# A change to a kernel

A Trainium2 kernel in raw Bass for eight cores. Each change is traced through the code before it is run; then its result is given, and at the end why.

## The inputs

From the reference program:

~~~python
D_MODEL = 1024
BATCH = 4
SEQ = 4096
DEPTH = 2
DEC_BATCH = 32
DEC_SEQ = 32
PAST_LEN = 4096
CHUNK = 64
N_MIXERS = 2
N_ATTN_LAYERS = (DEPTH + 1) // 2
N_GMLP_LAYERS = DEPTH // 2
HEAD_DIM = 64
N_HEADS = D_MODEL // HEAD_DIM
N_KV_HEADS = 4
GQA_GROUP = N_HEADS // N_KV_HEADS
WINDOW = 128
WIN_CHUNKS = WINDOW // CHUNK
QKV_DIM = (N_HEADS + 2 * N_KV_HEADS) * HEAD_DIM
GMLP_CHUNK = 128
GMLP_HALF = 3 * D_MODEL
GMLP_GROUPS = 8
GMLP_GROUP_DIM = GMLP_HALF // GMLP_GROUPS
D_FF = 4 * D_MODEL
PLE_DIM = 256
EPS = 1e-6
NEG_INF = -1e30
kernel_name = 'hybrid_swa_sink_gmlp_stream_step'
def setup_inputs(seed: int = 0) -> dict:
    key = jax.random.key(seed)
    ks = jax.random.split(key, 24)
    f32 = jnp.float32
    nrm = lambda k, shape, scale: jax.random.normal(k, shape, f32) * scale
    win_rows = min(WINDOW, PAST_LEN)
    return {
        'x_prompt': nrm(ks[0], (BATCH, SEQ, D_MODEL), 1.0),
        'x_sample': nrm(ks[1], (DEC_BATCH, DEC_SEQ, D_MODEL), 1.0),
        'p_prompt': nrm(ks[2], (DEPTH, BATCH, SEQ, PLE_DIM), 1.0),
        'p_sample': nrm(ks[3], (DEPTH, DEC_BATCH, DEC_SEQ, PLE_DIM), 1.0),
        'cache_k': nrm(ks[4], (N_ATTN_LAYERS, DEC_BATCH, win_rows, N_KV_HEADS, HEAD_DIM), 1.0),
        'cache_v': nrm(ks[5], (N_ATTN_LAYERS, DEC_BATCH, win_rows, N_KV_HEADS, HEAD_DIM), 1.0),
        'g_mix': 1.0 + nrm(ks[6], (DEPTH, D_MODEL), 0.05),
        'g_ffn': 1.0 + nrm(ks[7], (DEPTH, D_MODEL), 0.05),
        'g_ple': 1.0 + nrm(ks[8], (DEPTH, D_MODEL), 0.05),
        'attn_w_qkv': nrm(ks[9], (N_ATTN_LAYERS, D_MODEL, QKV_DIM), D_MODEL ** -0.5),
        'attn_q_norm': 1.0 + nrm(ks[10], (N_ATTN_LAYERS, HEAD_DIM), 0.05),
        'attn_k_norm': 1.0 + nrm(ks[11], (N_ATTN_LAYERS, HEAD_DIM), 0.05),
        'attn_sinks': nrm(ks[12], (N_ATTN_LAYERS, N_HEADS), 1.0),
        'attn_w_o': nrm(ks[13], (N_ATTN_LAYERS, N_HEADS * HEAD_DIM, D_MODEL), (N_HEADS * HEAD_DIM) ** -0.5),
        'gmlp_w_uv': nrm(ks[14], (N_GMLP_LAYERS, D_MODEL, 2 * GMLP_HALF), D_MODEL ** -0.5),
        'gmlp_v_norm': 1.0 + nrm(ks[15], (N_GMLP_LAYERS, GMLP_HALF), 0.05),
        'gmlp_w_s': nrm(ks[16], (N_GMLP_LAYERS, GMLP_GROUPS, GMLP_CHUNK, GMLP_CHUNK), 0.5 * GMLP_CHUNK ** -0.5),
        'gmlp_b_s': 1.0 + nrm(ks[17], (N_GMLP_LAYERS, GMLP_GROUPS, GMLP_CHUNK), 0.02),
        'gmlp_w_out': nrm(ks[18], (N_GMLP_LAYERS, GMLP_HALF, D_MODEL), GMLP_HALF ** -0.5),
        'ffn_w1': nrm(ks[19], (DEPTH, D_MODEL, D_FF), D_MODEL ** -0.5),
        'ffn_w2': nrm(ks[20], (DEPTH, D_FF, D_MODEL), D_FF ** -0.5),
        'ple_w_proj': nrm(ks[21], (DEPTH, PLE_DIM, D_MODEL), PLE_DIM ** -0.5),
        'ple_w_gate': nrm(ks[22], (DEPTH, D_MODEL, D_MODEL), D_MODEL ** -0.5),
    }
~~~

## The kernel

This version passes the check below. Parts that the changes do not touch are left out, as marked.

~~~python
from contextlib import ExitStack
import numpy as np
import concourse.bass as bass
import concourse.mybir as mybir
from concourse.bass_utils import run_bass_kernel_spmd
F32 = mybir.dt.float32
BF16 = mybir.dt.bfloat16
AF = mybir.ActivationFunctionType
ALU = mybir.AluOpType
AX = mybir.AxisListType
EPS = 1e-6
N_HEADS = 16
SLOPES = [2.0 ** (-8.0 * (h + 1) / N_HEADS) for h in range(N_HEADS)]
NEG = -32768.0
NST = 2
TPS = 8
TP = TPS * 128
TMAX = TP + 128
NTOK = NST * TP + 128
NWB = 6
SLOT = 4096
AW = 73728 // 2
CN_G = 0
CN_QK = 48
CN_QS = 50
CN_SINK = 58
CN_VG = 74
CN_N = 98
GCOL = {"n0": 0, "nh": 0, "gn": 8, "fn0": 16, "fn1": 24, "pn0": 32, "pn1": 40}
def groups_of(st):
    return [(0, 512), (512, 512)] + ([(TP, 128)] if st == NST - 1 else [])
def tiles_of(t0, n):
    return range(t0 // 128, (t0 + n) // 128)
def norm_tail(st, ph, gi):
    out = [("nm", st, ph, gi), ("rs", st, ph, gi)]
    if not ph.startswith("fn"):
        out += [("ap", st, ph, gi, c) for c in range(8)]
    return out
def merged(*parts):
    live = [[list(p), float(t), 0.0] for p, t in parts]
    out = []
    while live:
        s = min(live, key=lambda x: x[2] / x[1])
        if not s[0]:
            live.remove(s)
            continue
        steps, cost = s[0].pop(0)
        s[2] += cost
        out += steps
    return out
def flat(bundles):
    return [s for steps, _ in bundles for s in steps]
def qkv_bundles(st, gi, n, halo=False):
    out, wait = [], []
    chunks = [("kp", st, gi, p) for p in range(2)]
    tiles = [0] if halo else list(tiles_of(*groups_of(st)[gi]))
    cost = 8 * max(n, 128)
    for c in chunks:
        out.append(([c + (0,)] + wait + [c + (1,)], cost))
        wait = [("hb",) + c]
    for t in tiles:
        out.append(([("vp", st, gi, t)] + wait, 8 * 256))
        wait = []
    if not halo:
        for c in range(8):
            q = ("qp", st, gi, c)
            out.append(([q + (0,)] + wait + [q + (1,)], cost))
            wait = [("hb",) + q]
    out.append((wait, 0))
    return out
def rest_norm_bundles(st):
    out = []
    todo = ([("nh", "h")] if st == 0 else []) + [("n0", gi) for gi in range(1, len(groups_of(st)))]
    for ph, gi in todo:
        for c in range(8):
            out.append(([("sq", st, ph, gi, c)], 1024))
        out += [([], 1024), (norm_tail(st, ph, gi), 0)]
    return out
def attn_bundles(st, tiles):
    units = [(t, g) for t in tiles for g in range(4)]
    out = []
    for i in range(len(units) + 3):
        if i < len(units):
            for half in range(2):
                out.append(([("sc", st) + units[i] + (half,)], 1024))
        if 2 <= i < len(units) + 2:
            out.append(([("pv", st) + units[i - 2]], 1024))
        if i >= 3 and units[i - 3][1] == 3:
            out.append(([("tr", st, units[i - 3][0])], 1024))
    return out
def sample_bundles(st):
    out = []
    for g in range(4):
        for kt in range(5):
            out.append(([("ss", st, g, kt)], 1024))
        out.append(([("spv", st, g)], 2560))
    out.append(([("tr", st, TPS)], 1024))
    return out
def wo_bundles(st, gi, n):
    out = []
    for dc in range(8):
        steps = [("wo", st, gi, dc), ("cp", st, "fn0", gi, dc), ("sq", st, "fn0", gi, dc)]
        out.append((steps, 8 * max(n, 128)))
    out.append((norm_tail(st, "fn0", gi), 0))
    return out
def blocks8(kind, st, tag, ph, ng):
    seq = [(dc, gi) for dc in range(6) for gi in range(ng)] + [(dc, gi) for gi in range(ng) for dc in (6, 7)]
    out, wait = [], []
    for dc, gi in seq:
        out.append((kind, st) + tag + (dc, gi))
        out += wait
        if kind == "wx":
            out.append(("cp", st, ph, gi, dc))
        out.append(("sq", st, ph, gi, dc))
        wait = norm_tail(st, ph, gi) if dc == 7 else []
    return out, wait
def ffn_steps(st, l, wait):
    ng = len(groups_of(st))
    out = []
    for f in range(32):
        for gi in range(ng):
            out.append(("w1", st, l, f, gi))
            out += wait
            wait = []
    more, wait = blocks8("w2", st, (l,), "pn%d" % l, ng)
    return out + more, wait
def ple_bundles(st, l, gi, n, wait):
    out = []
    for dc in range(8):
        steps = [("pg", st, l, gi, dc)]
        if dc == 1 or (dc == 0 and n < 512):
            steps += wait
            wait = []
        if l == 0 and dc >= 1:
            steps.append(("sq", st, "gn", gi, dc - 1))
        out.append((steps, 10 * max(n, 128)))
    wait = []
    if l == 0:
        wait = [("sq", st, "gn", gi, 7)] + norm_tail(st, "gn", gi)
    return out, wait
def gmlp_steps(st, wait):
    grp = groups_of(st)
    ng = len(grp)
    out = []
    for gi in range(ng):
        for j in range(2):
            for i, t in enumerate(tiles_of(*grp[gi])):
                out.append(("vv", st, gi, j, t))
                if wait and i == 1:
                    out += wait
                    wait = []
    for j in range(2, 8):
        for gi in range(ng):
            out += [("vv", st, gi, j, t) for t in tiles_of(*grp[gi])]
    out += [("rv", st, gi) for gi in range(ng)]
    queue = []
    for g in range(8):
        for j in range(3):
            for gi in range(ng):
                out.append(("uu", st, g, j, gi))
                queue.append(("sp", st, g, j, gi))
                if len(queue) > 6:
                    out.append(queue.pop(0))
    out += queue
    more, wait = blocks8("wx", st, (), "fn1", ng)
    return out + more, wait
def stage_order(st):
    last = st == NST - 1
    grp = groups_of(st)
    ng = len(grp)
    out = [("begin", st)]
    if st == 0:
        for c in range(8):
            out.append(("sq", 0, "n0", 0, c))
        out += norm_tail(0, "n0", 0)
    out += merged((qkv_bundles(st, 0, 512), 65536 + 8192), (rest_norm_bundles(st), 9500 * (ng - 1)))
    if st == 0:
        out += flat(qkv_bundles(0, "h", 128, halo=True))
    rest = [b for gi in range(1, ng) for b in qkv_bundles(st, gi, grp[gi][1])]
    out += merged((attn_bundles(st, range(0, 4)), 58000), (rest, 74000 * (1.25 if last else 1)))
    out += merged((attn_bundles(st, range(4, 8)), 58000), (wo_bundles(st, 0, 512), 33000))
    if not last:
        out.append(("halo", st))
        out += flat(wo_bundles(st, 1, 512))[:-2]
    else:
        out += merged((sample_bundles(st), 31000), (wo_bundles(st, 1, 512), 33000))
        out += flat(wo_bundles(st, 2, 128))[:-2]
    steps, wait = ffn_steps(st, 0, norm_tail(st, "fn0", ng - 1))
    out += steps
    for gi in range(ng):
        bundles, wait = ple_bundles(st, 0, gi, grp[gi][1], wait)
        out += flat(bundles)
    steps, wait = gmlp_steps(st, wait)
    out += steps
    steps, wait = ffn_steps(st, 1, wait)
    out += steps
    for gi in range(ng):
        bundles, wait = ple_bundles(st, 1, gi, grp[gi][1], wait)
        if not last and gi == 1:
            pre = [([("sq", 1, "n0", 0, c)], 1500) for c in range(8)]
            pre.append((norm_tail(1, "n0", 0), 1500))
            out += merged((bundles, 41000), (pre, 24000))
        else:
            out += flat(bundles)
    return out
ORDER = [s for st in range(NST) for s in stage_order(st)]
class Count:
    def __init__(self):
        self.n = 0
        self.at = {}
    def mark(self, key):
        self.n += 1
        self.at[key] = self.n
    def __getitem__(self, key):
        return self.at[key]
WBLOCKS = []
# ... lines 217 to 226 left out
WIDX = {b: i for i, b in enumerate(WBLOCKS)}
def weights_of(s):
    k, st = s[0], s[1]
# ... lines 230 to 248 left out
BANK = {}
FULL = {}
STAT = Count()
SQ = Count()
RING = {}
RINGREL = {}
SU = Count()
ACCREL = {}
RS = Count()
AP = Count()
NA = Count()
RH = Count()
AD = Count()
ADREL = {}
HID = Count()
H = Count()
PU = {}
PUREL = {}
PR = Count()
US = Count()
SSQ = Count()
RVD = Count()
RVA = Count()
GN = Count()
VG = Count()
WLAST = {}
def tabulate():
# ... lines 276 to 278 left out
    def take(key, banks, name=None):
        name = name or tuple(banks)
        i = ring.get(name, 0)
        ring[name] = i + 1
        b = banks[i % len(banks)]
        used[b] += 1
        BANK[key] = (b, used[b])
        if key[0] not in ("rs", "hb"):
            filled[b] += 1
            FULL[key] = filled[b]
# ... lines 289 to 293 left out
    for s in ORDER:
        k, st = s[0], s[1]
        if k == "begin":
            pool = [0, 1, 2]
        elif k == "sq":
# ... lines 299 to 302 left out
            else:
                SU.mark(s)
                nring += 1
                RING[s] = nring
                RINGREL[nring] = s if s[4] < 7 else ("nm",) + s[1:4]
            if s[4] == 7 and region[1]:
                user[region] = s
        elif k == "cp":
            NA.mark(s)
        elif k == "nm":
            bank = 5 if s[2] == "nh" else 3 if s[2] == "fn0" else 3 + s[3]
            take(("rs",) + s[1:4], [bank])
            STAT.mark(s)
        elif k == "rs":
            RS.mark(s)
        elif k == "ap":
            AP.mark(s)
            user[2 if s[3] == "h" else s[3], False] = s
        elif k in ("kp", "qp"):
# ... lines 322 to 343 left out
        elif k in ("pv", "spv"):
# ... lines 345 to 397 left out
UKEY = {n: s[1:] for s, n in US.at.items()}
def build_program():
    nc = bass.Bass("TRN2", target_bir_lowering=False)
    def din(name, shape):
        return nc.dram_tensor(name, list(shape), F32, kind="ExternalInput").ap()
    def dout(name, shape):
        return nc.dram_tensor(name, list(shape), F32, kind="ExternalOutput").ap()
# ... lines 405 to 412 left out
    vgd = din("vgd", [3072])
# ... lines 414 to 416 left out
    cbias = din("cbias", [128, 9, 128])
# ... lines 418 to 433 left out
    gvs = dout("gvs", [128, 3072])
    es = ExitStack()
    def sem(name):
        return es.enter_context(nc.semaphore(name))
    def sb(name, shape, dt):
        return es.enter_context(nc.sbuf_tensor(name, list(shape), dt))
# ... lines 440 to 443 left out
    adr = [sb(f"ad{i}", [128, 512], F32) for i in range(3)]
    tp = sb("tp", [128, 512], F32)
    tph = [tp[:, 256 * i:256 * i + 256].bitcast(BF16) for i in range(2)]
    rs_t = sb("rstd", [128, TMAX], F32)
    bias4 = sb("bias4", [128, 9, 128], BF16)
# ... lines 449 to 462 left out
    rsv_t = sb("rsv", [128, 9], F32)
    wring = [sb(f"wr{i}", [128, SLOT], BF16) for i in range(NWB)]
    arena = sb("arena", [128, AW], BF16)
    pb = [es.enter_context(nc.psum_tensor(f"pb{i}", [128, 512], F32)) for i in range(8)]
    def carve(lo, shape, dt):
        n = int(np.prod(shape))
        if dt == F32:
            ap = arena[:, lo // 2:lo // 2 + 2 * n].bitcast(F32)
            assert lo + 4 * n <= 2 * AW
        else:
            ap = arena[:, lo // 2:lo // 2 + n]
            assert lo + 2 * n <= 2 * AW
        if len(shape) == 2:
            ap = ap.rearrange("p (a b) -> p a b", a=shape[0])
        elif len(shape) == 3:
            ap = ap.rearrange("p (a b c) -> p a b c", a=shape[0], b=shape[1])
        return ap
# ... lines 480 to 494 left out
    SLB = 9 * 384 * 2
    gvn = [carve((j + 1) * SLB, [9, 384], BF16) for j in range(8)]
    prd = [carve(g * SLB, [3, TMAX], BF16) for g in range(8)]
    gvall = carve(SLB, [8, 9 * 384], BF16)
    uring = [carve(9 * SLB + i * 1024, [512], BF16) for i in range(8)]
    vgr = [carve(9 * SLB + 8192 + i * 1536, [384], F32) for i in range(2)]
    full = [sem(f"full{b}") for b in range(8)]
    ev = [sem(f"evicted{b}") for b in range(8)]
    stat = sem("stat_mm")
    sqs = sem("square")
    sus = sem("square_summed")
    rss = sem("rstd_set")
    aps = sem("norm_applied")
    nas = sem("h_copied")
    rhs_ = sem("head_rstd")
# ... lines 510 to 523 left out
    vgs = sem("gv_out")
    nvst = sem("v_staged")
    kvi = sem("kv_cleared")
    wl = [sem(f"w_loaded{i}") for i in range(NWB)]
    xl = [[sem(f"x_loaded{gi}_{c}") for c in range(8)] for gi in range(3)]
# ... lines 529 to 531 left out
    cnl = sem("cn_loaded")
    hhl = sem("halo_x_loaded")
    bl = sem("bias_loaded")
    pl = sem("p_loaded")
    wsl = sem("spatial_loaded")
    kcl = sem("cache_loaded")
    vgl = [sem(f"vg_loaded{i}") for i in range(2)]
    gst = [sem(f"gv_stored{i}") for i in range(2)]
    outs = sem("small_stored")
    N_INI = 9
    def span_all(st):
        return TP + (128 if st == NST - 1 else 0)
    P_LOADS = {(0, 0): 16, (0, 1): 32, (1, 0): 48, (1, 1): 64}
    def xcount(st, gi):
        return 16 * (st + 1) if gi < 2 else 16
    def wslot(name, st):
        i = WIDX[name, st]
        return i % NWB, 16 * (i // NWB + 1)
    def wview(name, st, a, b):
        return wring[WIDX[name, st] % NWB][:, 0:a * b].rearrange("p (c f) -> p c f", c=a)
    def hview(s, c):
        _, st, ph, gi = s[:4]
        t0, n = (0, 128) if gi == "h" else groups_of(st)[gi]
        if ph == "nh":
            return hTh[:, c, :]
        if ph == "n0" and st == 1 and gi == 0:
            return xp[:, c, :]
        return hT[:, c, t0:t0 + n]
    def rsview(ph, gi, t0, n):
        return rs_t[:, TP:TP + 128] if ph == "nh" else rs_t[:, t0:t0 + n]
    def accview(st, ph, gi):
        if ph.startswith("pn"):
            return adr[gi][:] if gi < 2 else acc2
        t0, n = (TP, 128) if gi == "h" else groups_of(st)[gi]
        return rs_t[:, t0:t0 + n]
    def span(st, gi):
        return (0, 128) if gi == "h" else groups_of(st)[gi]
    def kjob(st, t, g):
        if t < 0:
            return ("kp", 0, "h", g // 2)
        return ("kp", st, next(i for i, x in enumerate(groups_of(st)) if t in tiles_of(*x)), g // 2)
    def vjob(st, t):
        if t < 0:
            return ("vp", 0, "h", 0)
        return ("vp", st, next(i for i, x in enumerate(groups_of(st)) if t in tiles_of(*x)), t)
    def gi_of(st, t):
        return next(i for i, x in enumerate(groups_of(st)) if t in tiles_of(*x))
    def kv_of(st, t, g):
        if t < 0:
            return khal[:, g, :], vhal[:, g, :]
        return kz[:, g, t * 128:(t + 1) * 128], va[:, t, g, :]
    def pe_program():
        pe = nc.tensor
        seen = set()
        def first(key):
            new = key not in seen
            seen.add(key)
            return new
        def weights(name, st, a, b):
            if first((name, st)):
                slot, value = wslot(name, st)
                pe.wait_ge(wl[slot], value)
            return wview(name, st, a, b)
        def bank(job):
            b, n = BANK[job]
            if n > 1:
                pe.wait_ge(ev[b], n - 1)
            return pb[b], full[b]
        def evicted(job):
            if first(("evicted", job)):
                b, n = BANK[job]
                pe.wait_ge(ev[b], n)
        def normed(st, ph, gi, c):
            if first(("ap", st, ph, gi, c)):
                pe.wait_ge(aps, AP["ap", st, ph, gi, c])
        def copied(st, ph, gi, c):
            if first(("cp", st, ph, gi, c)):
                pe.wait_ge(nas, NA["cp", st, ph, gi, c])
        pe.wait_ge(inis, N_INI)
        for s in ORDER:
            k, st = s[0], s[1]
            if k == "nm":
# ... lines 614 to 618 left out
                last = ("sq", st, ph, gi, 7)
                pe.wait_ge(sus, SU[last])
                pe.matmul(pb[b][:, 0:n], ones_d[:], sqr[(RING[last] - 1) % 3][:, 0:n], start=True, stop=True).then_inc(stat, 1)
            elif k in ("kp", "qp"):
                _, _, gi, c, half = s
# ... lines 624 to 651 left out
            elif k == "sc":
                _, _, t, g, half = s
                if st == 0 and t == 0:
                    if first("bias"):
                        pe.wait_ge(bl, 16)
                if first(("kv", st)):
                    pe.wait_ge(kvi, 3 * (st + 1))
# ... lines 659 to 808 left out
    def act_program():
        act = nc.scalar
        def square(key, src, n):
            i = RING[key]
            if i > 3:
                user = RINGREL[i - 3]
                if user[0] == "sq":
                    act.wait_ge(sus, SU[user])
                else:
                    act.wait_ge(stat, STAT[user])
            act.activation(sqr[(i - 1) % 3][:, 0:n], src, AF.Square).then_inc(sqs, 1)
        def ad_slot(key):
            i = AD[key]
            if i > 3:
                how, of = ADREL[i - 3]
                if how == "job":
                    b, n = BANK[of]
                    act.wait_ge(ev[b], n)
                elif how == "hid":
                    act.wait_ge(hids, HID[of])
                else:
                    act.wait_ge(hs, H[of])
            return adr[(i - 1) % 3]
# ... lines 832 to 834 left out
        for s in ORDER:
            k, st = s[0], s[1]
            if k == "sq":
# ... lines 838 to 843 left out
                elif ph == "n0":
                    act.wait_ge(xl[gi][c], xcount(st, gi))
                elif ph == "fn0":
                    b, use = BANK["wo", st, gi, c]
                    act.wait_ge(ev[b], use)
                elif ph == "fn1":
                    b, use = BANK["wx", st, c, gi]
                    act.wait_ge(ev[b], use)
                elif ph == "gn":
                    act.wait_ge(hs, H["pg", st, 0, gi, c])
                else:
                    act.wait_ge(hs, H["w2", st, int(ph[2]), c, gi])
                if c == 0:
                    if ph.startswith("pn"):
                        act.wait_ge(hids, HID["w1", st, int(ph[2]), 31, len(groups_of(st)) - 1])
                    user = ACCREL[s]
                    if user and user[0] == "ap":
                        act.wait_ge(aps, AP[user])
                    elif user and user[0] == "w2":
                        act.wait_ge(hs, H[user])
                    elif user:
# ... lines 865 to 875 left out
            elif k == "rs":
# ... lines 877 to 879 left out
                b, use = BANK[s]
                act.wait_ge(stat, STAT["nm", st, ph, gi])
                act.activation(r, pb[b][:, 0:n], AF.Ln, bias=epsb[:], scale=1.0).then_inc(ev[b], 1)
                act.wait_ge(ev[b], use)
                act.activation(r, r, AF.Exp, scale=(-1.0 if ph.startswith("fn") else -0.5)).then_inc(rss, 1)
            elif k in ("kp", "qp"):
                if s[4]:
                    b, _ = BANK[s[:4]]
                    n = span(st, s[2])[1]
                    act.wait_ge(full[b], FULL[s[:4]])
                    square(("hb",) + s[:4], pb[b][:, 0:n], n)
            elif k == "hb":
# ... lines 892 to 898 left out
            elif k == "vp":
                _, _, gi, t = s
                b, use = BANK[s]
                act.wait_ge(full[b], FULL[s])
                if gi != "h" and st == NST - 1 and t >= TPS - 1:
                    act.activation(stg[t - TPS + 1], pb[b][:, 0:256], AF.Copy).then_inc(nvst, 1)
                o = vhal[:, :, 0:64] if gi == "h" else va[:, t, :, 0:64]
                act.activation(o, pb[b][:, 0:256].rearrange("p (g d) -> p g d", g=4), AF.Copy).then_inc(ev[b], 1)
            elif k in ("sc", "ss"):
                b, use = BANK[s]
                slot, half = PU[s]
                if PUREL[s] is not None:
                    pvb, _ = BANK[PUREL[s]]
                    act.wait_ge(full[pvb], FULL[PUREL[s]])
                act.wait_ge(full[b], FULL[s])
                n = 256 if k == "sc" else 128
                for i in range(512 // n):
# ... lines 916 to 918 left out
            elif k == "w1":
                n = span(st, s[4])[1]
                b, use = BANK[s]
                r = ad_slot(s)
                act.wait_ge(full[b], FULL[s])
                act.activation(r[:, 0:n], pb[b][:, 0:n], AF.Relu).then_inc(ev[b], 1)
            elif k == "pg":
# ... lines 926 to 928 left out
                if s[3] == 0 and s[4] < 3 and (AD[s] - 1) % 3 < 2:
                    act.wait_ge(sus, SU["sq", st, "pn%d" % s[2], (AD[s] - 1) % 3, 7])
                act.wait_ge(full[b], FULL[s + ("g",)])
                act.activation(r[:, 0:n], pb[b][:, 0:n], AF.Sigmoid).then_inc(ev[b], 1)
            elif k == "vv":
                _, _, gi, j, t = s
                b, use = BANK[s]
                act.wait_ge(full[b], FULL[s])
                act.activation(gvn[j][:, t, :], pb[b][:, 0:384], AF.Gelu_apprx_tanh).then_inc(ev[b], 1)
            elif k == "rv":
                tl = tiles_of(*span(st, s[2]))
# ... lines 940 to 944 left out
            elif k == "uu":
# ... lines 946 to 948 left out
                if i > 8:
                    act.wait_ge(prs, PR[("sp",) + UKEY[i - 8]])
                act.wait_ge(full[b], FULL[s])
                act.activation(uring[(i - 1) % 8][:, 0:n], pb[b][:, 0:n], AF.Gelu_apprx_tanh).then_inc(ev[b], 1)
    def dve_program():
# ... lines 954 to 963 left out
        dve.wait_ge(pinis, 2)
        dve.tensor_copy(identb[:], adr[0][:, 0:128]).then_inc(inis, 1)
        dve.wait_ge(cnl, 16)
        dve.tensor_scalar(gq[:], cnt[:, CN_QS:CN_QS + 8], cnt[:, CN_QK:CN_QK + 1], None, ALU.mult).then_inc(inis, 1)
        dve.wait_ge(inis, N_INI)
        for s in ORDER:
# ... lines 970 to 979 left out
            elif k == "ap":
                _, _, ph, gi, c = s
                t0, n = span(st, gi)
                dve.wait_ge(rss, RS["rs", st, ph, gi])
                o = nTh[:, c, :] if ph == "nh" else nT[:, c, t0:t0 + n]
                g = GCOL[ph] + c
                dve.scalar_tensor_tensor(o, hview(s, c), cnt[:, g:g + 1], rsview(ph, gi, t0, n), ALU.mult, ALU.mult).then_inc(aps, 1)
            elif k == "hb":
                _, kind, sj, gi, p = s
# ... lines 989 to 993 left out
                if kind == "qp":
                    dve.scalar_tensor_tensor(qT[:, p, t0:t0 + n], x[:, 0:n], gq[:, p:p + 1], r[:, 0:n], ALU.mult, ALU.mult).then_inc(ev[b], 1)
                else:
                    if sj == NST - 1 and gi in (1, 2):
                        which, off = (1, 0) if gi == 2 else (0, n - 128)
                        dve.scalar_tensor_tensor(kf32[:, which, p, :], x[:, off:off + 128], cnt[:, CN_QK + 1:CN_QK + 2], r[:, off:off + 128], ALU.mult, ALU.mult).then_inc(kfs, 1)
                    for half in range(2):
                        lo, hi = 64 * half, 64 * half + 64
# ... lines 1002 to 1005 left out
            elif k in ("pv", "spv"):
# ... lines 1007 to 1011 left out
                if nrc == 0:
                    dve.wait_ge(esk, 1)
                dve.wait_ge(full[b], FULL[s])
                dve.tensor_tensor(rc[:], o3[:, :, 64], esink[:, 4 * g:4 * g + 4], ALU.add).then_inc(rcsem, 1)
                dve.wait_ge(rcsem, 2 * nrc + 1)
                dve.reciprocal(rc[:], rc[:]).then_inc(rcsem, 1)
                dve.wait_ge(rcsem, 2 * nrc + 2)
                dve.tensor_tensor(ot[:, g * 256:(g + 1) * 256].rearrange("p (h d) -> p h d", h=4), o3[:, :, 0:64], rc[:].unsqueeze(2).to_broadcast([128, 4, 64]), ALU.mult).then_inc(ev[b], 1)
                nrc += 1
            elif k == "tr":
                t = s[2]
                b, use = BANK[s]
                dve.wait_ge(full[b], FULL[s])
                dve.tensor_copy(qT[:, :, t * 128:(t + 1) * 128], pb[b][:].bitcast(BF16).rearrange("p (c q) -> p c q", c=8)).then_inc(ev[b], 1)
            elif k == "halo":
# ... lines 1027 to 1030 left out
                for i in range(2):
                    dve.tensor_tensor(WtT[:, i, :, :], wsf[:, i, :, :], trl.unsqueeze(1).to_broadcast([128, 8, 128]), ALU.mult).then_inc(setup2, 1)
            elif k in ("wo", "wx"):
                gi, dc = (s[2], s[3]) if k == "wo" else (s[3], s[2])
                t0, n = span(st, gi)
                b, use = BANK[s]
                dve.wait_ge(full[b], FULL[s])
                dve.tensor_tensor(hT[:, dc, t0:t0 + n], pb[b][:, 0:n], hT[:, dc, t0:t0 + n], ALU.add).then_inc(ev[b], 1)
            elif k == "w1":
                _, _, l, f, gi = s
                t0, n = span(st, gi)
                b, use = BANK[s]
                r = adr[(AD[s] - 1) % 3]
                if st == NST - 1 and l == 0 and f == 0:
                    dve.wait_ge(outs, 80)
                if st == NST - 1 and l == 1 and f == 0:
                    dve.wait_ge(gst[0], 64)
                    dve.wait_ge(gst[1], 64)
                if f == 0 and l == 0 and st == 0:
                    dve.wait_ge(setup2, 2)
                dve.wait_ge(ev[b], use)
                dve.tensor_tensor(hid[:, f, t0:t0 + n], r[:, 0:n], r[:, 0:n], ALU.mult).then_inc(hids, 1)
            elif k == "w2":
                _, _, l, dc, gi = s
                t0, n = span(st, gi)
                b, use = BANK[s]
                dve.wait_ge(rss, RS["rs", st, "fn%d" % l, gi])
                dve.wait_ge(full[b], FULL[s])
                if H[s] > 1:
                    dve.wait_ge(hs, H[s] - 1)
                dve.tensor_tensor(tp[:, 0:n], pb[b][:, 0:n], rs_t[:, t0:t0 + n], ALU.mult).then_inc(ev[b], 1)
                dve.wait_ge(ev[b], use)
                dve.tensor_tensor(hT[:, dc, t0:t0 + n], tp[:, 0:n], hT[:, dc, t0:t0 + n], ALU.add).then_inc(hs, 1)
            elif k == "pg":
# ... lines 1065 to 1069 left out
                dve.wait_ge(ev[bg], useg)
                dve.tensor_tensor(r[:, 0:n], pb[b][:, 0:n], r[:, 0:n], ALU.mult).then_inc(ev[b], 1)
                dve.wait_ge(ev[b], use)
                dve.tensor_tensor(hT[:, dc, t0:t0 + n], hT[:, dc, t0:t0 + n], r[:, 0:n], ALU.add).then_inc(hs, 1)
            elif k == "vv":
# ... lines 1075 to 1079 left out
                x = gvn[j][:, t, :]
                dve.scalar_tensor_tensor(tph[SSQ[s] % 2][:, 0:384], x, 1.0, x, ALU.mult, ALU.mult, accum_out=ssq_t[:, t * 8 + j:t * 8 + j + 1]).then_inc(ssqs, 1)
            elif k == "rv":
                tl = tiles_of(*span(st, s[2]))
                gi = s[2]
                for t in tl:
                    dve.wait_ge(ssqs, SSQ["vv", st, gi, 7, t])
                    dve.reduce_sum(rsv_t[:, t:t + 1], ssq_t[:, t * 8:(t + 1) * 8], axis=AX.X).then_inc(rvd, 1)
                dve.wait_ge(rva, RVA[s + ("exp",)])
                for t in tl:
                    if t == TPS:
                        for j in range(8):
                            dve.wait_ge(vgl[j % 2], 16 * (j // 2 + 1))
                            dve.scalar_tensor_tensor(vgr[j % 2], gvn[j][:, t, :], rsv_t[:, t:t + 1], vgr[j % 2], ALU.mult, ALU.mult).then_inc(vgs, 1)
                        dve.wait_ge(vgs, 8)
                    v = gvall[:, :, t * 384:(t + 1) * 384]
                    dve.tensor_scalar(v, v, rsv_t[:, t:t + 1], None, ALU.mult).then_inc(gns, 1)
            elif k == "sp":
                _, _, g, j, gi = s
                t0, n = span(st, gi)
                cc = 3 * g + j
                b, use = BANK[s]
                if PR[s] > 2:
                    dve.wait_ge(prs, PR[s] - 2)
                dve.wait_ge(full[b], FULL[s])
                sg = tph[PR[s] % 2]
                i = 32 if gi == 2 else 128
                x = pb[b][:, 0:n].rearrange("p (t i) -> p t i", i=i)
                bias = bbc[:, g * 128:g * 128 + i].unsqueeze(1).to_broadcast([128, n // i, i])
                dve.scalar_tensor_tensor(sg[:, 0:n].rearrange("p (t i) -> p t i", i=i), x, cnt[:, CN_VG + cc:CN_VG + cc + 1], bias, ALU.mult, ALU.add).then_inc(ev[b], 1)
                dve.wait_ge(ev[b], use)
                ub, un = BANK[("uu",) + s[1:]]
                dve.wait_ge(ev[ub], un)
                u = uring[(US[("uu",) + s[1:]] - 1) % 8]
                dve.tensor_tensor(prd[g][:, j, t0:t0 + n], u[:, 0:n], sg[:, 0:n], ALU.mult).then_inc(prs, 1)
    def pool_program():
        pool = nc.gpsimd
        pool.memset(adr[0][:, 0:128], 0.0).then_inc(pinis, 1)
        pool.wait_ge(pinis, 1)
        pool.affine_select(out=adr[0][:, 0:128], in_=adr[0][:, 0:128], pattern=[[-1, 128]], compare_op=ALU.not_equal, fill=1.0, base=0, channel_multiplier=1).then_inc(pinis, 1)
        source = {"wkv": w_kv, "wq0": w_q[0], "wq1": w_q[1], "wo0": w_o[0], "wo1": w_o[1]}
        for j in range(8):
            source.update({"v%d" % j: w_v[j], "u%d" % j: w_u[j], "x%d" % j: w_x[j]})
            for l in range(2):
                source.update({"a%d%d" % (l, j): w_1[l, j], "b%d%d" % (l, j): w_2[l, j]})
        for l in range(2):
            source.update({"p%d" % l: w_p[l], "g%d0" % l: w_g[l, 0], "g%d1" % l: w_g[l, 1]})
        def load_p(st, l):
            n = span_all(st)
            pool.dma_start(out=pT[:, :, 0:n], in_=pTd[l, :, :, st * TP:st * TP + n]).then_inc(pl, 16)
        def load_block(i):
            name, st = WBLOCKS[i]
            src = source[name]
            if i >= NWB:
                gone = WBLOCKS[i - NWB]
                b, _ = BANK[WLAST[gone]]
                pool.wait_ge(full[b], FULL[WLAST[gone]])
                if gone == ("g01", 0):
                    load_p(0, 1)
                elif gone == ("g11", 0):
                    load_p(1, 0)
                    pool.dma_start(out=kcz, in_=ckz.rearrange("p b g k -> p b (g k)")).then_inc(kcl, 16)
                    pool.wait_ge(kvi, 7)
                    for b4 in range(4):
                        pool.dma_start(out=vca[:, b4, :, 0:64], in_=cvv[:, b4, :, :]).then_inc(kcl, 16)
                elif gone == ("g01", 1):
                    load_p(1, 1)
            a, f = src.shape[1], src.shape[2]
            pool.dma_start(out=wview(name, st, a, f), in_=src).then_inc(wl[i % NWB], 16)
        for i in range(NWB):
            load_block(i)
        pool.dma_start(out=bias4[:], in_=cbias).then_inc(bl, 16)
        load_p(0, 0)
        after = {}
        for i in range(NWB, len(WBLOCKS)):
            job = WLAST[WBLOCKS[i - NWB]]
            after.setdefault(job[:-1] if job[0] == "pg" else job, []).append(i)
        for s in ORDER:
            if s[0] == "sq" and s[4] > 0:
                _, st, ph, gi, c = s
                n = span(st, gi)[1]
                x = sqr[(RING[s] - 1) % 3][:, 0:n]
                pool.wait_ge(sqs, SQ[s])
                if c > 1:
                    pool.wait_ge(sus, SU["sq", st, ph, gi, c - 1])
                pool.tensor_tensor(x if c == 7 else accview(st, ph, gi), accview(st, ph, gi), x, ALU.add).then_inc(sus, 1)
            job = s[:4] if s[0] == "qp" and s[4] else s
            for i in after.pop(job, []):
                load_block(i)
        assert not after
    def sp_program():
        sp = nc.sync
        def load_x(st, gi, c):
            t0, n = groups_of(1)[gi]
            sp.dma_start(out=hT[:, c, t0:t0 + n], in_=xT[:, c, st * TP + t0:st * TP + t0 + n]).then_inc(xl[gi][c], 16)
        sp.dma_start(out=cnt[:], in_=cn).then_inc(cnl, 16)
        for c in range(8):
            load_x(0, 0, c)
        sp.dma_start(out=hTh, in_=xhT).then_inc(hhl, 16)
        for c in range(8):
            load_x(0, 1, c)
        sp.dma_start(out=wsf, in_=wsT.rearrange("s p g i -> p s g i")).then_inc(wsl, 16)
        sp.dma_start(out=trl, in_=trilT).then_inc(wsl, 16)
        sp.dma_start(out=bbc[:], in_=bsd.partition_broadcast(128)).then_inc(wsl, 16)
        sp.dma_start(out=nks0, in_=ck[:, 32:128, :]).then_inc(outs, 16)
        sp.dma_start(out=nvs0, in_=cv[:, 32:128, :]).then_inc(outs, 16)
        for c in range(8):
            load_x(1, 2, c)
        for s in ORDER:
            k, st = s[0], s[1]
            if k == "vp" and s[2] != "h" and st == NST - 1 and s[3] >= TPS - 1:
                i = s[3] - TPS + 1
                sp.wait_ge(nvst, i + 1)
                sp.dma_start(out=nvs1 if i else nvp, in_=stg[i]).then_inc(outs, 16)
            elif k == "hb" and s[1:] == ("kp", NST - 1, 2, 1):
                sp.wait_ge(kfs, 4)
                sp.dma_start(out=nkT, in_=kf32).then_inc(outs, 16)
            elif k == "rv" and s[2] == 2:
                for j in range(10):
                    if j >= 2:
                        sp.wait_ge(vgs, j - 1)
                        sp.dma_start(out=gvs[:, (j - 2) * 384:(j - 1) * 384], in_=vgr[j % 2]).then_inc(gst[j % 2], 16)
                    if j < 8:
                        if j >= 2:
                            sp.wait_ge(gst[j % 2], 16 * (j // 2))
                        else:
                            b, _ = BANK["vv", st, 0, 0, 0]
                            sp.wait_ge(full[b], FULL["vv", st, 0, 0, 0])
                        sp.dma_start(out=vgr[j % 2], in_=vgd[j * 384:(j + 1) * 384].partition_broadcast(128)).then_inc(vgl[j % 2], 16)
            elif k == "w2" and s == ("w2", 0, 1, 7, 1):
                sp.wait_ge(hs, H[s])
                for c in range(8):
                    sp.dma_start(out=xp[:, c, :], in_=xT[:, c, TP:TP + 512]).then_inc(xpl[c], 16)
            elif k == "pg" and s[2] == 1:
                _, _, _, gi, dc = s
                t0, n = span(st, gi)
                sp.wait_ge(hs, H[s])
                sp.dma_start(out=yT[:, dc, st * TP + t0:st * TP + t0 + n], in_=hT[:, dc, t0:t0 + n]).then_inc(ys[gi][dc] if gi < 2 else ys2, 16)
                if st == 0 and dc == 7:
                    for c in range(8):
                        sp.wait_ge(ys[gi][c], 16)
                        load_x(1, gi, c)
        for gi in range(2):
            for c in range(8):
                sp.wait_ge(ys[gi][c], 32)
        sp.wait_ge(ys2, 128)
        sp.wait_ge(outs, 80)
        for i in range(2):
            sp.wait_ge(gst[i], 64)
    sp_program()
    pool_program()
    act_program()
    dve_program()
    pe_program()
    es.close()
# ... lines 1235 to 1243 left out
    cbias = np.stack([prev, own, prev0, own, s_own] + sc, axis=1).astype(np.float32)
# ... lines 1245 to 1250 left out
_PROG = {}
def make_in_maps(inp, n_cores):
# ... lines 1253 to 1257 left out
    def kblocks(w, cols):
        k, n = w.shape
        return np.ascontiguousarray(w.reshape(k // 128, 128, n // cols, cols).transpose(2, 1, 0, 3))
# ... lines 1261 to 1271 left out
    qk = np.stack([np.tile(f(inp["attn_q_norm"])[0], 2), np.tile(f(inp["attn_k_norm"])[0], 2)], 1)
    shared = dict(
        vgd=f(inp["gmlp_v_norm"])[0], wsT=wsT, bsd=f(inp["gmlp_b_s"])[0].reshape(-1),
# ... lines 1275 to 1313 left out
    gvs = np.zeros((1, 4 * n_cores, 32, 3072), np.float32)
# ... lines 1315 to 1329 left out
        gvs[0, s] = r["gvs"].reshape(4, 32, 3072)
    return (y_prompt, y_sample, nkp, nvp, nks, nvs, gvs)
def kernel(**inputs):
    n_cores = 8
    if "p" not in _PROG:
        _PROG["p"] = build_program()
    nc = _PROG["p"]
    in_maps = make_in_maps(inputs, n_cores)
    res = run_bass_kernel_spmd(nc, in_maps, core_ids=list(range(n_cores)))
    return assemble(res.results, n_cores)
~~~

## The check

Each version is built for the chip and then run in the instruction-level simulator with its race detector on. The run must end, and the outputs must be finite and agree with the reference within bounds. A version can fail by a data race, a semaphore race, a deadlock, NaN or inf, wrong values, a read of memory that it has not written, or a refusal by the build. The simulator fills memory that was never written with NaN and refuses most reads of bytes that still belong to an earlier tile.

## Change 1, to the kernel above

~~~diff
--- before.py
+++ after.py
@@ -31,11 +31,16 @@
     return [(0, 512), (512, 512)] + ([(TP, 128)] if st == NST - 1 else [])
 def tiles_of(t0, n):
     return range(t0 // 128, (t0 + n) // 128)
-def norm_tail(st, ph, gi):
-    out = [("nm", st, ph, gi), ("rs", st, ph, gi)]
+def norm_tail(st, ph, gi, lag=0):
+    out = [[] for _ in range(lag)] + [[("nm", st, ph, gi), ("rs", st, ph, gi)]]
     if not ph.startswith("fn"):
-        out += [("ap", st, ph, gi, c) for c in range(8)]
+        out += [[("ap", st, ph, gi, c), ("ap", st, ph, gi, c + 1)] for c in range(0, 8, 2)]
     return out
+def unslot(slots):
+    return [s for slot in slots for s in slot]
+def pairwise(x, y):
+    n = max(len(x), len(y))
+    return [(x[i] if i < len(x) else []) + (y[i] if i < len(y) else []) for i in range(n)]
 def merged(*parts):
     live = [[list(p), float(t), 0.0] for p, t in parts]
     out = []
@@ -68,14 +73,9 @@
             wait = [("hb",) + q]
     out.append((wait, 0))
     return out
-def rest_norm_bundles(st):
-    out = []
-    todo = ([("nh", "h")] if st == 0 else []) + [("n0", gi) for gi in range(1, len(groups_of(st)))]
-    for ph, gi in todo:
-        for c in range(8):
-            out.append(([("sq", st, ph, gi, c)], 1024))
-        out += [([], 1024), (norm_tail(st, ph, gi), 0)]
-    return out
+def rest_norm_bundles(st, ph, gi):
+    out = [([("sq", st, ph, gi, c)], 1024) for c in range(8)]
+    return out + [([], 2048)] + [(slot, 512) for slot in norm_tail(st, ph, gi)]
 def attn_bundles(st, tiles):
     units = [(t, g) for t in tiles for g in range(4)]
     out = []
@@ -96,13 +96,14 @@
         out.append(([("spv", st, g)], 2560))
     out.append(([("tr", st, TPS)], 1024))
     return out
-def wo_bundles(st, gi, n):
+def wo_bundles(st, gi, n, wait=()):
     out = []
     for dc in range(8):
         steps = [("wo", st, gi, dc), ("cp", st, "fn0", gi, dc), ("sq", st, "fn0", gi, dc)]
+        if dc == 1:
+            steps += wait
         out.append((steps, 8 * max(n, 128)))
-    out.append((norm_tail(st, "fn0", gi), 0))
-    return out
+    return out, unslot(norm_tail(st, "fn0", gi))
 def blocks8(kind, st, tag, ph, ng):
     seq = [(dc, gi) for dc in range(6) for gi in range(ng)] + [(dc, gi) for gi in range(ng) for dc in (6, 7)]
     out, wait = [], []
@@ -112,31 +113,37 @@
         if kind == "wx":
             out.append(("cp", st, ph, gi, dc))
         out.append(("sq", st, ph, gi, dc))
-        wait = norm_tail(st, ph, gi) if dc == 7 else []
-    return out, wait
+        wait = unslot(norm_tail(st, ph, gi)) if dc == 7 and gi == 0 else []
+    return out, [norm_tail(st, ph, gi, gi if ng == 3 else 1) for gi in range(1, ng)]
 def ffn_steps(st, l, wait):
     ng = len(groups_of(st))
     out = []
     for f in range(32):
         for gi in range(ng):
             out.append(("w1", st, l, f, gi))
-            out += wait
-            wait = []
-    more, wait = blocks8("w2", st, (l,), "pn%d" % l, ng)
-    return out + more, wait
+            out += wait.pop(0) if wait else []
+    more, tails = blocks8("w2", st, (l,), "pn%d" % l, ng)
+    return out + more, tails
 def ple_bundles(st, l, gi, n, wait):
     out = []
     for dc in range(8):
         steps = [("pg", st, l, gi, dc)]
-        if dc == 1 or (dc == 0 and n < 512):
-            steps += wait
-            wait = []
+        steps += wait.pop(0) if wait else []
         if l == 0 and dc >= 1:
             steps.append(("sq", st, "gn", gi, dc - 1))
+        if dc == 7:
+            steps += unslot(wait)
         out.append((steps, 10 * max(n, 128)))
-    wait = []
-    if l == 0:
-        wait = [("sq", st, "gn", gi, 7)] + norm_tail(st, "gn", gi)
+    return out, [[("sq", st, "gn", gi, 7)], []] + norm_tail(st, "gn", gi) if l == 0 else []
+def gate_bundles(st, l, tails):
+    grp = groups_of(st)
+    out, wait = [], tails[0]
+    late = []
+    if len(tails) > 1:
+        wait, late = pairwise(wait, tails[1][:3]), tails[1][3:]
+    for gi in range(len(grp)):
+        bundles, wait = ple_bundles(st, l, gi, grp[gi][1], pairwise(wait, late) if gi == 1 else wait)
+        out += [list(steps) for steps, _ in bundles]
     return out, wait
 def gmlp_steps(st, wait):
     grp = groups_of(st)
@@ -144,15 +151,16 @@
     out = []
     for gi in range(ng):
         for j in range(2):
-            for i, t in enumerate(tiles_of(*grp[gi])):
+            for t in tiles_of(*grp[gi]):
                 out.append(("vv", st, gi, j, t))
-                if wait and i == 1:
-                    out += wait
-                    wait = []
+                out += wait.pop(0) if wait else []
+    order = [2, 0, 1] if ng == 3 else [0, 1]
     for j in range(2, 8):
-        for gi in range(ng):
+        for gi in order:
             out += [("vv", st, gi, j, t) for t in tiles_of(*grp[gi])]
-    out += [("rv", st, gi) for gi in range(ng)]
+            if j == 7 and gi == 2:
+                out.append(("rv", st, gi))
+    out += [("rv", st, gi) for gi in range(2)]
     queue = []
     for g in range(8):
         for j in range(3):
@@ -162,47 +170,54 @@
                 if len(queue) > 6:
                     out.append(queue.pop(0))
     out += queue
-    more, wait = blocks8("wx", st, (), "fn1", ng)
-    return out + more, wait
+    more, tails = blocks8("wx", st, (), "fn1", ng)
+    return out + more, unslot_pairs(tails)
+def unslot_pairs(tails):
+    wait = []
+    for t in tails:
+        wait = pairwise(wait, t)
+    return wait
 def stage_order(st):
     last = st == NST - 1
     grp = groups_of(st)
     ng = len(grp)
     out = [("begin", st)]
     if st == 0:
-        for c in range(8):
-            out.append(("sq", 0, "n0", 0, c))
-        out += norm_tail(0, "n0", 0)
-    out += merged((qkv_bundles(st, 0, 512), 65536 + 8192), (rest_norm_bundles(st), 9500 * (ng - 1)))
-    if st == 0:
+        out += [("sq", 0, "n0", 0, c) for c in range(8)]
+        out += unslot(norm_tail(0, "n0", 0))
+        out += merged((qkv_bundles(0, 0, 512), 40960), (rest_norm_bundles(0, "nh", "h"), 12800))
         out += flat(qkv_bundles(0, "h", 128, halo=True))
-    rest = [b for gi in range(1, ng) for b in qkv_bundles(st, gi, grp[gi][1])]
+    else:
+        out += flat(qkv_bundles(st, 0, 512))
+    rest = []
+    for gi in range(1, ng):
+        rest += rest_norm_bundles(st, "n0", gi) + qkv_bundles(st, gi, grp[gi][1])
     out += merged((attn_bundles(st, range(0, 4)), 58000), (rest, 74000 * (1.25 if last else 1)))
-    out += merged((attn_bundles(st, range(4, 8)), 58000), (wo_bundles(st, 0, 512), 33000))
+    wo, wait = wo_bundles(st, 0, 512)
+    out += merged((attn_bundles(st, range(4, 8)), 58000), (wo, 33000))
+    wo, wait = wo_bundles(st, 1, 512, wait)
     if not last:
         out.append(("halo", st))
-        out += flat(wo_bundles(st, 1, 512))[:-2]
+        out += flat(wo)
     else:
-        out += merged((sample_bundles(st), 31000), (wo_bundles(st, 1, 512), 33000))
-        out += flat(wo_bundles(st, 2, 128))[:-2]
-    steps, wait = ffn_steps(st, 0, norm_tail(st, "fn0", ng - 1))
+        out += merged((sample_bundles(st), 31000), (wo, 33000))
+        wo, wait = wo_bundles(st, 2, 128, wait)
+        out += flat(wo)
+    steps, tails = ffn_steps(st, 0, [[], wait])
     out += steps
-    for gi in range(ng):
-        bundles, wait = ple_bundles(st, 0, gi, grp[gi][1], wait)
-        out += flat(bundles)
+    gates, wait = gate_bundles(st, 0, tails)
+    out += unslot(gates)
     steps, wait = gmlp_steps(st, wait)
     out += steps
-    steps, wait = ffn_steps(st, 1, wait)
+    steps, tails = ffn_steps(st, 1, wait)
     out += steps
-    for gi in range(ng):
-        bundles, wait = ple_bundles(st, 1, gi, grp[gi][1], wait)
-        if not last and gi == 1:
-            pre = [([("sq", 1, "n0", 0, c)], 1500) for c in range(8)]
-            pre.append((norm_tail(1, "n0", 0), 1500))
-            out += merged((bundles, 41000), (pre, 24000))
-        else:
-            out += flat(bundles)
-    return out
+    gates, _ = gate_bundles(st, 1, tails)
+    if not last:
+        for c in range(8):
+            gates[4 + c].append(("sq", 1, "n0", 0, c))
+        for i, slot in enumerate(norm_tail(1, "n0", 0)):
+            gates[(13, 14, 14, 15, 15)[i]] += slot
+    return out + unslot(gates)
 ORDER = [s for st in range(NST) for s in stage_order(st)]
 class Count:
     def __init__(self):
@@ -310,7 +325,7 @@
         elif k == "cp":
             NA.mark(s)
         elif k == "nm":
-            bank = 5 if s[2] == "nh" else 3 if s[2] == "fn0" else 3 + s[3]
+            bank = 5 if s[2] == "nh" else 3 if s[2] in ("n0", "fn0") else 3 + s[3]
             take(("rs",) + s[1:4], [bank])
             STAT.mark(s)
         elif k == "rs":
@@ -498,6 +513,7 @@
     gvall = carve(SLB, [8, 9 * 384], BF16)
     uring = [carve(9 * SLB + i * 1024, [512], BF16) for i in range(8)]
     vgr = [carve(9 * SLB + 8192 + i * 1536, [384], F32) for i in range(2)]
+    vgr += [a[:, 0:384] for a in adr] + [rs_t[:, 384 * i:384 * i + 384] for i in range(3)]
     full = [sem(f"full{b}") for b in range(8)]
     ev = [sem(f"evicted{b}") for b in range(8)]
     stat = sem("stat_mm")
@@ -535,8 +551,8 @@
     pl = sem("p_loaded")
     wsl = sem("spatial_loaded")
     kcl = sem("cache_loaded")
-    vgl = [sem(f"vg_loaded{i}") for i in range(2)]
-    gst = [sem(f"gv_stored{i}") for i in range(2)]
+    vgl = sem("vg_loaded")
+    gst = sem("gv_stored")
     outs = sem("small_stored")
     N_INI = 9
     def span_all(st):
@@ -854,6 +870,8 @@
                 else:
                     act.wait_ge(hs, H["w2", st, int(ph[2]), c, gi])
                 if c == 0:
+                    if ph == "fn1" and st == NST - 1:
+                        act.wait_ge(gst, 128)
                     if ph.startswith("pn"):
                         act.wait_ge(hids, HID["w1", st, int(ph[2]), 31, len(groups_of(st)) - 1])
                     user = ACCREL[s]
@@ -1044,8 +1062,7 @@
                 if st == NST - 1 and l == 0 and f == 0:
                     dve.wait_ge(outs, 80)
                 if st == NST - 1 and l == 1 and f == 0:
-                    dve.wait_ge(gst[0], 64)
-                    dve.wait_ge(gst[1], 64)
+                    dve.wait_ge(gst, 128)
                 if f == 0 and l == 0 and st == 0:
                     dve.wait_ge(setup2, 2)
                 dve.wait_ge(ev[b], use)
@@ -1088,9 +1105,9 @@
                 dve.wait_ge(rva, RVA[s + ("exp",)])
                 for t in tl:
                     if t == TPS:
+                        dve.wait_ge(vgl, 128)
                         for j in range(8):
-                            dve.wait_ge(vgl[j % 2], 16 * (j // 2 + 1))
-                            dve.scalar_tensor_tensor(vgr[j % 2], gvn[j][:, t, :], rsv_t[:, t:t + 1], vgr[j % 2], ALU.mult, ALU.mult).then_inc(vgs, 1)
+                            dve.scalar_tensor_tensor(vgr[j], gvn[j][:, t, :], rsv_t[:, t:t + 1], vgr[j], ALU.mult, ALU.mult).then_inc(vgs, 1)
                         dve.wait_ge(vgs, 8)
                     v = gvall[:, :, t * 384:(t + 1) * 384]
                     dve.tensor_scalar(v, v, rsv_t[:, t:t + 1], None, ALU.mult).then_inc(gns, 1)
@@ -1145,11 +1162,18 @@
                 elif gone == ("g01", 1):
                     load_p(1, 1)
             a, f = src.shape[1], src.shape[2]
+            if i == 0:
+                for c in range(4):
+                    pool.wait_ge(xl[0][c], 16)
+            if i == 3:
+                pool.dma_start(out=bias4[:], in_=cbias).then_inc(bl, 16)
+                for c in range(8):
+                    pool.wait_ge(xl[1][c], 16)
             pool.dma_start(out=wview(name, st, a, f), in_=src).then_inc(wl[i % NWB], 16)
+            if i == NWB - 1:
+                load_p(0, 0)
         for i in range(NWB):
             load_block(i)
-        pool.dma_start(out=bias4[:], in_=cbias).then_inc(bl, 16)
-        load_p(0, 0)
         after = {}
         for i in range(NWB, len(WBLOCKS)):
             job = WLAST[WBLOCKS[i - NWB]]
@@ -1175,9 +1199,13 @@
         sp.dma_start(out=cnt[:], in_=cn).then_inc(cnl, 16)
         for c in range(8):
             load_x(0, 0, c)
+        sp.wait_ge(wl[WIDX["wq0", 0]], 16)
         sp.dma_start(out=hTh, in_=xhT).then_inc(hhl, 16)
+        sp.wait_ge(wl[WIDX["wq1", 0]], 16)
         for c in range(8):
             load_x(0, 1, c)
+        for c in range(8):
+            sp.wait_ge(xl[1][c], 16)
         sp.dma_start(out=wsf, in_=wsT.rearrange("s p g i -> p s g i")).then_inc(wsl, 16)
         sp.dma_start(out=trl, in_=trilT).then_inc(wsl, 16)
         sp.dma_start(out=bbc[:], in_=bsd.partition_broadcast(128)).then_inc(wsl, 16)
@@ -1195,17 +1223,13 @@
                 sp.wait_ge(kfs, 4)
                 sp.dma_start(out=nkT, in_=kf32).then_inc(outs, 16)
             elif k == "rv" and s[2] == 2:
-                for j in range(10):
-                    if j >= 2:
-                        sp.wait_ge(vgs, j - 1)
-                        sp.dma_start(out=gvs[:, (j - 2) * 384:(j - 1) * 384], in_=vgr[j % 2]).then_inc(gst[j % 2], 16)
-                    if j < 8:
-                        if j >= 2:
-                            sp.wait_ge(gst[j % 2], 16 * (j // 2))
-                        else:
-                            b, _ = BANK["vv", st, 0, 0, 0]
-                            sp.wait_ge(full[b], FULL["vv", st, 0, 0, 0])
-                        sp.dma_start(out=vgr[j % 2], in_=vgd[j * 384:(j + 1) * 384].partition_broadcast(128)).then_inc(vgl[j % 2], 16)
+                for j in range(8):
+                    sp.wait_ge(vgs, j + 1)
+                    sp.dma_start(out=gvs[:, j * 384:(j + 1) * 384], in_=vgr[j]).then_inc(gst, 16)
+            elif k == "vv" and s == ("vv", NST - 1, 0, 2, 0):
+                sp.wait_ge(aps, AP["ap", st, "gn", 2, 7])
+                for j in range(8):
+                    sp.dma_start(out=vgr[j], in_=vgd[j * 384:(j + 1) * 384].partition_broadcast(128)).then_inc(vgl, 16)
             elif k == "w2" and s == ("w2", 0, 1, 7, 1):
                 sp.wait_ge(hs, H[s])
                 for c in range(8):
@@ -1224,8 +1248,7 @@
                 sp.wait_ge(ys[gi][c], 32)
         sp.wait_ge(ys2, 128)
         sp.wait_ge(outs, 80)
-        for i in range(2):
-            sp.wait_ge(gst[i], 64)
+        sp.wait_ge(gst, 128)
     sp_program()
     pool_program()
     act_program()
~~~

### Trace

1. Hunks in order.
- `norm_tail` returns slots with a `lag`; `unslot` and `pairwise` are new.
- `rest_norm_bundles` takes one norm.
- `wo_bundles` returns its tail. `blocks8` places only the gi 0 tail.
- `ffn_steps`, `ple_bundles`, `gate_bundles` and `gmlp_steps` spread tails and move `rv` gi 2 forward.
- `stage_order` puts the n0 norms into attention and spreads the stage 1 prefetch norm.
- The n0 `nm` moves to bank 3.
- `vgr` grows to eight views: two in arena, three in `adr`, three in `rs_t`.
- `vgl` and `gst` become single semaphores, with new waits on ACT, DVE and SP.
- Pool and SP startup DMAs gain waits.

2. Does every norm precede its reader in ORDER? With ng=2, `tails[0]` is `[], [nm,rs], ap01, ap23, ap45, ap67`: six slots after pg gi 0 dc 0..5, before pg gi 1. With ng=3, gi 1 has lag 1 and finishes at dc 5. For gi 2, `[], [], [nm,rs]` go in gi 0 and the four ap slots are `late`, paired into gi 1, before pg gi 2. The gn list `[sq7], [], [nm,rs], 4 ap` is seven slots in eight dc. The last one lands after the first seven vv of gi 0 (two j by four tiles is eight). In stage 0, vv gi 0 needs only gn gi 0, done during gi 1. The conditional in the `return` covers only the second tuple element, so l=1 returns `[]`. Everything is emitted.

3. Does an `ap` overwrite nT that PE still reads? The `ap` waits `rss`, which follows `stat` from `nm`. The tensor engine page of the Trainium skill says matmuls complete in program order. gn gi 0 `nm` sits in gi 1 slot 2, after all pg gi 0. Stage 1 n0 gi 0 `nm` sits in `gates[13]`, after pg gi 0 (0..7), and its ap steps follow in 14 and 15. For pn, `nm` follows every w1. The old readers have finished in each case.

4. Square ring of three: can ACT wait on a `nm` that PE cannot reach? `RINGREL` releases square 7 at its `nm`, so the third later ring square waits there.
- wo: gi 1 dc 0 goes to the accumulator; dc 1 is one ring square, then `nm`.
- pn with ng=3: after gi 1 square 7 come gi 2 squares 6 and 7; then `nm` gi 1 at dc 1 and `nm` gi 2 at dc 2, before gn square 1 of gi 0.
- First merge: nh steps are 1024/12800 = 0.08 and qp steps 0.1. Square 7 goes out at 0.56 with qkv at 0.6; the empty bundle brings nh to 0.80; `nm` follows qkv at 0.8 or, on a tie, 0.9. That is two or three qp squares between. A third does wait for `nm`, but its `hb` sits in the next qkv bundle, after `nm`. PE reaches `nm` needing only work ahead of that third square.
- In `rest`, squares, gap, nm and qkv are sequential.
No cycle on the printed lines.

5. Bank 3 for n0. `take` numbers uses in ORDER, and PE waits `ev[b]` at n-1. n0 gi 1 comes after the earlier qkv's last `hb`; n0 gi 2 comes after the final `(wait, 0)` of gi 1. fn0 already used bank 3 beside attention. The pools in `tabulate` are partly left out; the use counts follow ORDER in any case.

6. Accumulators on `rs_t`. n0 stage 1 gi 0 squares start at `gates[4]`, after ap pn1 gi 0 which sits in `blocks8`; `ACCREL` makes ACT wait that `ap`. gn gi 2 begins after `late` aps. pn accumulators in `adr[0]`, `adr[1]` keep their `sus` wait before pg reuses the slots; those squares still precede pg.

7. Are `adr` and `rs_t` free when SP loads `vgr`? At `("vv", 1, 0, 2, 0)` SP waits `aps` at `AP["ap",1,"gn",2,7]`, the last gn apply, emitted earlier during j 0 and 1. All gn applies, the last readers of `rs_t`, are at or below that count. That apply depends on gn square 7 of gi 2, which waited `hs` for the last pg, so the last DVE read of `adr` is done. The old arena views lie at 70400 to 73472 of 73728 bytes; the earlier w2 matmuls, which read `hid` there, are complete through `nm`. `rs_t` views end at column 1152 = TMAX.

8. Who next overwrites them? fn1 accumulates into `rs_t`: ACT waits `gst` 128 at c == 0 in the last stage, before any fn1 square and hence before Pool's sums. `adr` is next written by ACT's Relu in w1 l=1, later on ACT than those fn1 squares, whose wait already covered all eight stores. DVE's w1 wait covers `hid` over the arena views. Between, vv, rv, uu, sp and wx use `gvn`, `tph`, `uring`, `prd`, hT. Nothing unguarded remains.

9. Single semaphores. `vgl` gets 8×16 and its only wait is 128; `gst` likewise for ACT, DVE and SP. The DMA page warns that a partial count cannot name the landed transfer; only the full sum is used. SP stores view j after `vgs` j+1, incremented in DVE order. `gst` depends on DVE `rv` gi 2, which precedes wx, so ACT's wait is reachable.

10. `rv` gi 2 now follows vv j=7 of gi 2, before gi 0 and 1. Its reduce waits `SSQ["vv",st,2,7,t]`; all j<7 for tile 8 were earlier. It scales only tile 8 of `gvall`, untouched by later vv. The final `rv` gi 1 waits the last `ssqs`, which frees `tph` for sp. ACT's body for rv and the count marks are partly left out; tables follow ORDER. Last uses of v7 move to gi 1, and `WLAST` is built in lines left out.

11. Startup cycle? Pool i=0 waits `xl[0][0..3]`, which SP issues first. Blocks 0, 1, 2 are wkv, wq0, wq1 by first use. SP waits wq0, loads hTh, waits wq1, loads gi 1. Pool waits `xl[1]` only before i=3, after issuing 0..2. No cycle. Could the 16 waits be met by other increments? The second load of slots 1 and 2 needs stage 0 qp of gi 1, which needs the x that SP issues after those waits; the second `xl` load comes a stage later. Both are ordered.

12. Pool at `g11` waits `kvi` 7 at pg(0,1,1,7). Stage 1 n0 squares sit in `gates[4..11]`, so Pool has already summed them; `nm` and `ap` need nothing further from Pool, and the engines can reach `begin`.

13. Weighing: no fault found. The riskiest access is the `vgr` reuse of `rs_t` and `adr`, closed by SP's `aps` wait before and ACT's `gst` 128 wait after. The remaining doubt lies in lines left out of `tabulate` and ACT's `rv`. The forecast is a pass.

Verdict before the run: it passes the check (chance of passing: 80 in 100).

### Result

The version passed the check.

## Why change 1 passed

A near version deadlocked:

~~~text
DeadlockException: Deadlock detected!
simulate(): machine quiescent with 5 timeline(s) still parked — deadlock:
  Core 0: ACT waits for PE, PE waits for ACT.
  Core 0: ACT is stuck at I-4036 (EventSemaphore, just before kernel.py:832): stat_mm (Sem116) is 73 and must be >= 74. PE I-18407 (Matmult, kernel.py:634) would add 1, but comes 55 instructions after I-18352, where PE is stuck; 9 more instructions would add to it.
  Core 0: PE is stuck at I-18352 (EventSemaphore, just before kernel.py:782): evicted0 (Sem108) is 143 and must be >= 144. ACT I-4052 (Activation, kernel.py:947) would add 1, but comes 16 instructions after I-4036, where ACT is stuck; 89 more instructions would add to it.
[cut]
~~~

From that version to this one:

~~~diff
--- before.py
+++ after.py
@@ -138,7 +138,10 @@
 def gate_bundles(st, l, tails):
     grp = groups_of(st)
-    out, wait = [], []
+    out, wait = [], tails[0]
+    late = []
+    if len(tails) > 1:
+        wait, late = pairwise(wait, tails[1][:3]), tails[1][3:]
     for gi in range(len(grp)):
-        bundles, wait = ple_bundles(st, l, gi, grp[gi][1], pairwise(tails[gi] if gi < len(tails) else [], wait))
+        bundles, wait = ple_bundles(st, l, gi, grp[gi][1], pairwise(wait, late) if gi == 1 else wait)
         out += [list(steps) for steps, _ in bundles]
     return out, wait
~~~

The easiest place to break is the square ring in `ffn_steps`/`gate_bundles` with three groups. Squares use `sqr[(i - 1) % 3]`, and a group's square 7 is released only by its `("nm",)` matmul (`RINGREL`). So the third later ring square makes ACT wait on `stat`. This rule comes from the code.

After pn0 group 2's square 7, the next ring squares are gn group 0's c = 1, 2, 3, issued at `pg` dc 2, 3, 4. Square 3 therefore needs pn0 group 2's `nm`. The line `pairwise(wait, tails[1][:3])` puts that `nm` in slot 2, inside `pg` group 0 dc 2 and ahead of square 1, because the wait slot is appended before the square.

The near version passed `tails[1]` to group 1, so the same `nm` stood at dc 2 of `pg` group 1. ACT then waits at square 3 for `stat_mm` 74, while PE, still short of that matmul, waits for evicted0, which needs an ACT activation behind the square. The message shows this: ACT's I-4036, PE's I-18352, and the missing increment 55 PE instructions further on.

The count agrees: 22 norm matmuls up to pn0 group 2, plus 52 `hb` head norms (22 in stage 0, 30 in stage 1), is 74, if each `hb` adds one (that line is left out). The message's "9 more instructions" points to the same matmul: after pn0 group 2's `nm` in stage 1 only the norms of gn, fn1 and pn1 remain, three each.

The trace in hindsight. The forecast was right. Step 4 decided it: it asked the ring-against-`nm` question and placed group 2's `nm` at dc 2 before gn square 1, which is the placement the near version lacked. Step 2 located the same slots, with the four `late` applies in group 1. Recounted: 12800 for the nh bundles (8192 + 2048 + 2560), 73472 bytes for the arena end, 1152 columns of `rs_t`. Left-out lines carried step 11's block order and its "second load of slots 1 and 2", part of step 5's pools and step 10's `rv` marks and `WLAST`. The pass settles those for the simulator only; a chip was not run.

To carry over. When norm steps are spread over later work, count the ring squares issued between a group's last square and its releasing matmul for each group count, and check that PE reaches that matmul before it needs an eviction that ACT issues after the square that waits.
